# Encoder layer with gated feed-forwards, latent and neighbourhood attention, gated embedding

A Trainium2 kernel in Tile, and a series of changes to it. Each change is traced through the code, then its result is given.

The kernel unrolls every weight product into a list `grans`. A unit gives granules of a few K tiles, and a `Block` gives `Plain` granules and pairs of `SevenA` and `SevenB` granules that trade eight products for seven. `convert` loads weights ahead into `R` tiles and splits them into high and low float32r parts in the tags `W0` to `W5`, and TensorE accumulates three products per pair of operands in PSUM tags of one bank each. Attention steps and the later parts of evacuations are queued with `at` and run after the matmuls of their step. Every tag of `mem` and `psum` has one slot, so a tile can be written only when every read of the tag's earlier tile is done. Tile derives the semaphores, and the Python list `free` decides which `W` tags may be drawn.

## The inputs

The reference program's inputs, by name, type and shape:

~~~text
x: float32 [1, 256, 2048]
p: float32 [1, 1, 256, 256]
ffn1_norm: float32 [1, 2048]
ffn1_w_gate: float32 [1, 2048, 5632]
ffn1_w_up: float32 [1, 2048, 5632]
ffn1_w_down: float32 [1, 5632, 2048]
mix_norm: float32 [1, 2048]
w_in: float32 [1, 2048, 8256]
q_a_norm: float32 [1, 512]
w_uq: float32 [1, 512, 1536]
kv_a_norm: float32 [1, 512]
w_ukv: float32 [1, 512, 2048]
na_rpb: float32 [1, 8, 15, 31]
w_branch_a: float32 [1, 1024, 2048]
w_branch_b: float32 [1, 1024, 2048]
w_out: float32 [1, 2048, 2048]
ffn2_norm: float32 [1, 2048]
ffn2_w_gate: float32 [1, 2048, 5632]
ffn2_w_up: float32 [1, 2048, 5632]
ffn2_w_down: float32 [1, 5632, 2048]
pl_norm: float32 [1, 2048]
w_pl: float32 [1, 256, 2048]
w_pl_gate: float32 [1, 2048, 2048]
final_norm: float32 [2048]
~~~

## The kernel

This version passes the check below. Parts that the changes do not touch are left out, as marked.

~~~python
from contextlib import ExitStack
import concourse.bass as bass
import concourse.tile as tile
from concourse import mybir
from concourse._compat import with_exitstack
F32 = mybir.dt.float32
F32R = mybir.dt.float32r
I32 = mybir.dt.int32
AF = mybir.ActivationFunctionType
ALU = mybir.AluOpType
AX = mybir.AxisListType
P = 128
T = 256
D = 2048
FF = 5632
NC_FF = FF // 512
EPS = 1e-6
PARTS = ((0, 4), (4, 8), (8, 11))
SEVEN = {2, 4, 6}
MLA_SCALE = 192 ** -0.5
NA_SCALE = 128 ** -0.5
@with_exitstack
def encoder_kernel(ctx, tc, x, p, ffn1_norm, ffn1_w_gate, ffn1_w_up, ffn1_w_down, mix_norm, w_in,
# ... lines 24 to 28 left out
    cst = ctx.enter_context(tc.tile_pool(name="cst", bufs=1))
    act = ctx.enter_context(tc.tile_pool(name="act", bufs=1))
    mem = ctx.enter_context(tc.tile_pool(name="mem", bufs=1))
    tmp = ctx.enter_context(tc.tile_pool(name="tmp", bufs=2))
    psum = ctx.enter_context(tc.tile_pool(name="psum", bufs=1, space=bass.MemoryType.PSUM))
    V, S, G, PE = nc.vector, nc.scalar, nc.gpsimd, nc.tensor
    count = [0]
    def nm(s):
        count[0] += 1
        return f"{s}_{count[0]}"
    XPLACE = [("X0", 0), ("X0", 1), ("X2", 0), ("X3", 0), ("X4", 0), ("X3", 1), ("X6", 0), ("X7", 0)]
    HPLACE = [("H0", 0), ("H0", 1), ("H1", 0), ("H4", 0), ("H2", 0), ("H4", 1), ("H3", 0), ("H5", 0)]
    MPLACE = [("X4", 0), ("X4", 1), ("X6", 0), ("H1", 0), ("X7", 0), ("H1", 1), ("H2", 0), ("H4", 0)]
    APART = ["H2", "W4", "W5", "H3"]
    def piece(tag, shape, dt=F32):
        return mem.tile(shape, dt, tag=tag, name=nm(tag))
    seven_on = [False]
    turn = {"acc": 0, "side": 0, "raw": 0, "block": 0}
    def psum_tile(i):
        return psum.tile([P, 512], F32, tag=f"B{i}", name=nm(f"B{i}"))
    def bank():
        if seven_on[0]:
            turn["block"] += 1
            return psum_tile((0, 1, 2, 1, 2)[turn["block"] - 1])
        turn["side"] += 1
        return psum_tile(4 + turn["side"] % 4)
    def acc_bank():
        turn["acc"] += 1
        return psum_tile((turn["acc"] - 1) % 4)
    def raw_piece(shape):
        turn["raw"] += 1
        return piece(f"R{turn['raw'] % 3}", shape)
    grans = []
    tasks = {}
    step = [0]
    free = [f"W{i}" for i in range(6)]
    def at(d, fn):
        tasks.setdefault(step[0] + d, []).append(fn)
    def split(hi, lo, r):
        S.copy(hi, r)
        V.tensor_tensor(out=lo, in0=r, in1=hi.bitcast(F32), op=ALU.subtract)
    def triple(o, x, hi, lo, start, stop):
        xh, xl = x
        PE.matmul(o, xl, hi, start=start, stop=False)
        PE.matmul(o, xh, hi, start=False, stop=False)
        PE.matmul(o, xh, lo, start=False, stop=stop)
    class Unit:
        def __init__(self, src, K, N, xop, evac, by_token=False, xtile=None):
            self.src, self.K, self.N, self.xop, self.evac, self.by_token = src, K, N, xop, evac, by_token
            self.xtile = xtile or (lambda kt, t: tuple(a[:, t * P:t * P + P] for a in xop(kt)))
            self.per = 1024 // N
            self.load = 2 * self.per if N == 512 else self.per
            self.raw = self.ps = None
            self.kept = []
            self.early = not grans
            if self.early:
                self.load = 2
            for k0 in range(0, K, self.per):
                grans.append(Granule(self, k0, min(self.per, K - k0)))
    class Granule:
        pool = 4
        def __init__(self, u, k0, nk):
            self.u, self.k0, self.nk = u, k0, nk
            self.apart = u.by_token and k0 // nk > 3
            self.need = 0 if self.apart else 1
            self.tags = []
        def conv(self):
            u, k0, nk = self.u, self.k0, self.nk
            if k0 % u.load == 0:
                n = min(u.load, u.K - k0)
                if u.early and k0 < 12:
                    if k0 % 4 == 0:
                        u.space = piece(f"H{k0 // 4}", [P, 4, u.N])
                    u.raw = u.space[:, k0 % 4:k0 % 4 + 2, :]
                else:
                    u.raw = raw_piece([P, n, u.N])
                nc.sync.dma_start(u.raw, u.src(k0, n))
            r = u.raw[:, k0 % u.load:k0 % u.load + nk, :]
            both = piece(APART[k0 // nk - 4], [P, 2, nk, u.N], F32R) if self.apart else \
                piece(self.tags[0], [P, 2, nk, u.N], F32R)
            self.hi, self.lo = both[:, 0], both[:, 1]
            split(self.hi, self.lo, r)
        def matmuls(self):
            u, k0, nk, hi, lo = self.u, self.k0, self.nk, self.hi, self.lo
            if k0 == 0:
                u.ps = [acc_bank() for _ in range(2 if u.N == 512 else 1)]
# ... lines 115 to 137 left out
    def unit(*a, **k):
        Unit(*a, **k)
    class Block:
        def __init__(self, srcs, form, n, done):
            self.srcs, self.form, self.done = srcs, form, done
            self.q = {}
            self.begun = set()
            self.last = max(i for i in SEVEN if i < n)
            for i in range(n):
                if i in SEVEN:
                    grans.append(SevenA(self, i))
                    grans.append(SevenB(self, i))
                else:
                    grans.append(Plain(self, i, i == n - 1))
# ... lines 152 to 160 left out
        def late(self):
            q = self.q
            def first():
# ... lines 164 to 166 left out
                V.tensor_tensor(out=self.w, in0=q[3], in1=self.w, op=ALU.add)
            def rest():
                self.done(self.u, self.w, self.v, self.c)
            return first, rest
        def load(self, i, raw):
            for w in range(2):
                d = raw[:, 2 * w:2 * w + 2, :]
                nc.sync.dma_start(d if w == 0 else d[:, ::-1, :], self.srcs[w](2 * i, 2))
# ... lines 175 to 179 left out
    class Pair:
        pool, need = 6, 2
        def __init__(self, blk, i, end=False):
            self.blk, self.i, self.end, self.tags = blk, i, end, []
        def hilo(self, n):
            self.hi = piece(self.tags[0], [P, n, 512], F32R)
            self.lo = piece(self.tags[1], [P, n, 512], F32R)
    raws = {}
    class Plain(Pair):
        def conv(self):
            raw = raw_piece([P, 4, 512])
            self.blk.load(self.i, raw)
            self.hilo(4)
            split(self.hi, self.lo, raw)
# ... lines 194 to 205 left out
        def conv(self):
            raw = raw_piece([P, 4, 512])
            raws[id(self.blk), self.i] = raw
            self.blk.load(self.i, raw)
            self.hilo(3)
            split(self.hi, self.lo, raw[:, 0:3, :])
            V.tensor_tensor(out=raw[:, 0:4:3, :], in0=raw[:, 0:3:2, :],
                            in1=raw[:, 3:4, :].to_broadcast([P, 2, 512]), op=ALU.add)
            V.tensor_tensor(out=raw[:, 2, :], in0=raw[:, 0, :], in1=raw[:, 2, :], op=ALU.add)
            V.tensor_tensor(out=raw[:, 1, :], in0=raw[:, 2, :], in1=raw[:, 1, :], op=ALU.add)
# ... lines 216 to 221 left out
        def conv(self):
            raw = raws.pop((id(self.blk), self.i))
            self.hilo(4)
            split(self.hi[:, 0:4:3, :], self.lo[:, 0:4:3, :], raw[:, 0:4:3, :])
            split(self.hi[:, 1:3, :], self.lo[:, 1:3, :], raw[:, 1:3, :])
# ... lines 227 to 233 left out
    def rows(w, c0, N=512):
        def src(k0, nk):
            return w[k0 * P:(k0 + nk) * P, c0:c0 + N].rearrange("(k p) n -> p k n", p=P)
        return src
    ident = cst.tile([P, P], F32, name="ident")
    G.memset(ident, 1.0)
    G.affine_select(out=ident, in_=ident, pattern=[[1, P]], compare_op=ALU.is_equal,
                    fill=0.0, base=0, channel_multiplier=-1)
    grow = cst.tile([72, P], F32, name="grow")
    warm = cst.tile([P, 1], F32, name="warm")
    S.activation(warm, ident[:, 0:1], AF.Sigmoid)
    h = act.tile([P, 2, D], F32, name="h")
# ... lines 246 to 255 left out
    cosT = cst.tile([P, 2, 32], F32, name="cosT")
    sinT = cst.tile([P, 2, 32], F32, name="sinT")
    G.dma_start(cosT, rope_cos.rearrange("(t p) d -> p t d", p=P))
    G.dma_start(sinT, rope_sin.rearrange("(t p) d -> p t d", p=P))
    gT = cst.tile([P, 72], F32, name="gT")
    def gains(a, b):
        gps = bank()
        PE.transpose(gps[:, 0:b], grow[0:b, :], ident[0:b, 0:b])
        V.tensor_copy(gT[:, a:b], gps[:, a:b])
    window = cst.tile([P, 64], F32, name="window")
    def make_window():
        G.memset(window, 0.0)
        for r in range(2):
            q = window[64 * r:64 * r + 64, :]
            G.affine_select(out=q[:, 0:48], in_=q[:, 0:48], pattern=[[1, 48]],
                            compare_op=ALU.is_ge, fill=-1e30, base=-55, channel_multiplier=1)
            G.affine_select(out=q[:, 16:64], in_=q[:, 16:64], pattern=[[-1, 48]],
                            compare_op=ALU.is_ge, fill=-1e30, base=54, channel_multiplier=-1)
    def split_bank(ps, dst, j, gc):
        hi = dst[:, 0, 2 * j:2 * j + 2, :]
        lo = dst[:, 1, 2 * j:2 * j + 2, :]
        if gc is None:
            S.copy(hi, ps.rearrange("p (k t) -> p k t", k=2))
            V.tensor_tensor(out=lo, in0=ps.rearrange("p (k t) -> p k t", k=2), in1=hi.bitcast(F32), op=ALU.subtract)
            return
        for k in range(2):
            g = gT[:, gc + 2 * j + k:gc + 2 * j + k + 1]
            S.activation(hi[:, k, :], ps[:, k * T:k * T + T], AF.Copy, scale=g)
        for k in range(2):
            g = gT[:, gc + 2 * j + k:gc + 2 * j + k + 1]
            pk = ps[:, k * T:k * T + T]
            V.scalar_tensor_tensor(out=lo[:, k, :], in0=pk, scalar=g, in1=hi[:, k, :].bitcast(F32),
                                   op0=ALU.mult, op1=ALU.subtract)
# ... lines 289 to 297 left out
    def sums(a, o):
        def both(out, x, y, op):
            V.tensor_tensor(out=out, in0=x, in1=y, op=op)
        both(o[:, 0, :], a[:, 0, :], a[:, 3, :], ALU.subtract)
        both(o[:, 3, :], a[:, 1, :], a[:, 0, :], ALU.subtract)
        both(o[:, 1, :], o[:, 0, :], a[:, 1, :], ALU.subtract)
        both(o[:, 2, :], a[:, 2, :], o[:, 1, :], ALU.add)
    def plain_tiles(src, i):
        ps = bank()
        for j, (k, t) in enumerate(((0, 1), (0, 0), (1, 0), (1, 1))):
            PE.transpose(ps[:, j * P:j * P + P], src(t, 2 * i + k), ident)
        return ps
    def h_tile(t, kt):
        return h[:, t, kt * P:kt * P + P]
    shared = {}
    def place(where, i):
        tag, half = where[i]
        if i in SEVEN:
            return piece(tag, [P, 2, 8, P], F32R)
        if half == 0:
            shared[tag] = piece(tag, [P, 2, 2, 4, P], F32R)
        return shared[tag][:, half]
    def scaled(o, ps, gc):
        if gc is None:
            S.copy(o, ps)
            return
        for k in range(2):
            S.activation(o[:, k * T:k * T + T], ps[:, k * T:k * T + T], AF.Copy, scale=gT[:, gc + k:gc + k + 1])
    def plain_form(f, ps, gc):
        hi, lo = [f[:, b, 0:4, :].rearrange("p a b -> p (a b)") for b in range(2)]
        scaled(hi, ps, gc)
        if gc is None:
            V.tensor_tensor(out=lo, in0=ps, in1=hi.bitcast(F32), op=ALU.subtract)
            return
        for k in range(2):
            c = slice(k * T, k * T + T)
            V.scalar_tensor_tensor(out=lo[:, c], in0=ps[:, c], scalar=gT[:, gc + k:gc + k + 1],
                                   in1=hi[:, c].bitcast(F32), op0=ALU.mult, op1=ALU.subtract)
    pending = []
    def flush():
        while pending:
            pending.pop()()
    def make_form(where, i, j, src, gc=None, full=False, scratch="Z"):
        ps = plain_tiles(src, j)
        f = place(where, i)
        if i not in SEVEN:
            plain_form(f, ps, gc)
            return f
        flush()
        z = piece(scratch, [P, 8, P])
        c = 0 if full else 1
        scaled(z[:, 0:4, :].rearrange("p a b -> p (a b)"), ps, gc)
        sums(z[:, 0:4, :], z[:, 4:8, :])
        pending.append(lambda: split(f[:, 0, c:8], f[:, 1, c:8], z[:, c:8, :]))
        at(1, flush)
        return f
    def new_forms(n, gname, full):
        for i in sorted((2 * n, 2 * n + 1), key=lambda i: i in SEVEN):
            forms[i] = make_form(XPLACE, i, i, h_tile, gcol[gname] + 2 * i, full)
    zs = []
    def first_form(i):
        ps = plain_tiles(h_tile, i)
        f = forms[i] = place(XPLACE, i)
        if i not in SEVEN:
            plain_form(f, ps, 2 * i)
            return
        if not zs:
            zs.append(piece("Z", [P, 4, 4, P]))
        z = zs[0][:, i // 2]
        scaled(z.rearrange("p a b -> p (a b)"), ps, 2 * i)
        split(f[:, 0, 0:4], f[:, 1, 0:4], z)
    def more_form(i):
        e = tmp.tile([P, 4, P], F32, tag="pt", name=nm("e"))
        sums(zs[0][:, i // 2], e)
        at(1, lambda: split(forms[i][:, 0, 4:8], forms[i][:, 1, 4:8], e))
    def first_tile(kt, t):
        f = forms[kt // 2]
        n = ((1, 0), (2, 3))[kt % 2][t]
        return f[:, 0, n, :], f[:, 1, n, :]
    def form_of(table):
        def form(i):
            f = table[i]
            return lambda n: (f[:, 0, n, :], f[:, 1, n, :])
        return form
    def narrow_x(kt):
        f = forms[kt // 2]
        return [f[:, b, 1::-1, :] if kt % 2 == 0 else f[:, b, 2:4, :] for b in range(2)]
    def square_sum(src, o):
        j = tmp.tile([P, 512], F32, tag="s", name=nm("sq"))
        S.activation(j, src, AF.Square, accum_out=o)
    def small(shape, dt=F32, tag=None):
        return cst.tile(shape, dt, tag=tag or nm("c"), name=nm("sm"))
# ... lines 390 to 409 left out
    def rstd_of(ss, n):
        z = small([P, 2], tag="rz")
        V.tensor_scalar(out=z, in0=ss, scalar1=1.0 / n, scalar2=EPS, op0=ALU.mult, op1=ALU.add)
        return rsqrt(z, 2)
# ... lines 414 to 429 left out
        def f():
            stat_chunk(phase, n)
            if n == 3:
                stat_done(phase)
        at(d, f)
    def tmps(tag):
        return [tmp.tile([P, 512], F32, tag=tag, name=nm(tag)) for _ in range(2)]
    def added(n, nxt, full=True):
        def done(c11, c12, c21, c22):
            for k, t, o in ((n, 0, c11), (n, 1, c21), (n + 1, 0, c12), (n + 1, 1, c22)):
# ... lines 440 to 453 left out
            def tr(j):
                i = 2 * m + j
                hidden[i] = make_form(HPLACE, i, j, lambda t, kt: a[t][:, kt * P:kt * P + P])
# ... lines 457 to 469 left out
        def gate_evac(ps):
            at(4, lambda: gate_late(ps))
# ... lines 472 to 494 left out
    def mixer():
        M = {}
        lat = {}
        def hold():
            for w in ("W4", "W5"):
                free.remove(w)
        def loose():
            free.extend(("W4", "W5"))
        def latents(c11, c12, c21, c22):
            r = rstd["mix"]
            def tr(which, place, z):
                lat[which] = piece(place, [P, 2, 4, T], F32R)
                transpose_chunk(z, lat[which], gcol[which])
                ss = small([P, 2], tag="lss" + which)
                for t in range(2):
                    square_sum(z[t], ss[:, t:t + 1])
                rstd[which] = rstd_of(ss, 512)
            for d, (which, place, z) in enumerate((("kva", "H0", (c11, c21)), ("qa", "H2", (c12, c22)))):
                for t in range(2):
                    V.tensor_scalar(out=z[t], in0=z[t], scalar1=r[:, t:t + 1], scalar2=None, op0=ALU.mult)
                at(1 + 2 * d, lambda which=which, place=place, z=z: tr(which, place, z))
        def lop(which):
            def f(kt):
                d = lat[which]
                return d[:, 0, kt, :], d[:, 1, kt, :]
            return f
        def rope(dst, src, t, heads, w1, w2):
            x1, x2 = src[:, :, 0:32], src[:, :, 32:64]
            c = cosT[:, t, :][:, None, :].to_broadcast([P, heads, 32])
            s = sinT[:, t, :][:, None, :].to_broadcast([P, heads, 32])
            V.tensor_tensor(out=dst[:, :, 0:32], in0=x1, in1=c, op=ALU.mult)
            V.tensor_tensor(out=w1, in0=x2, in1=s, op=ALU.mult)
            V.tensor_tensor(out=dst[:, :, 32:64], in0=x2, in1=c, op=ALU.mult)
            V.tensor_tensor(out=w2, in0=x1, in1=s, op=ALU.mult)
            V.tensor_tensor(out=dst[:, :, 0:32], in0=dst[:, :, 0:32], in1=w1, op=ALU.subtract)
            V.tensor_tensor(out=dst[:, :, 32:64], in0=dst[:, :, 32:64], in1=w2, op=ALU.add)
        def kr_evac(ps):
            krT = tmp.tile([64, T], F32, tag="s", name=nm("krT"))
            V.tensor_copy(krT, ps[0][0:64, 0:T])
            def tr1():
                r = rstd["mix"]
                b = bank()
                for t in range(2):
                    PE.transpose(b[:, t * 64:t * 64 + 64], krT[:, t * P:t * P + P], ident[0:64, 0:64])
                kr = []
                for t in range(2):
                    z = tmp.tile([P, 1, 64], F32, tag="s", name=nm("krz"))
                    V.tensor_scalar(out=z[:, 0, :], in0=b[:, t * 64:t * 64 + 64], scalar1=r[:, t:t + 1], scalar2=None,
                                    op0=ALU.mult)
                    o = tmp.tile([P, 2, 64], F32, tag="pt", name=nm("kro"))
                    w = small([P, 2, 32], tag="krw")
                    rope(o[:, 0:1, :], z, t, 1, w[:, 0:1, :], w[:, 1:2, :])
                    V.tensor_copy(o[:, 1, :], o[:, 0, :])
                    kr.append(o)
                def tr2():
                    hold()
                    M["qk_r"] = piece("W5", [P, 6, T])
                    G.memset(M["qk_r"][64:128, 4, :], 0.0)
                    G.memset(M["qk_r"][0:64, 5, :], 0.0)
                    b2 = bank()
                    for t in range(2):
                        PE.transpose(b2[:, t * P:t * P + P], kr[t].rearrange("p a d -> p (a d)"), ident)
                    V.tensor_copy(M["qk_r"][0:64, 4, :], b2[0:64, 0:T])
                    V.tensor_copy(M["qk_r"][64:128, 5, :], b2[64:128, 0:T])
                at(2, tr2)
            at(1, tr1)
        def ukv_evac(u):
            def f(ps):
                if u == 0:
                    M["knv"] = [piece(w, [P, 8, 256]) for w in ("H5", "Z")]
                    M["knT"] = piece("W4", [P, 8, T])
                for t in range(2):
                    o = M["knv"][t][:, 2 * u:2 * u + 2, :]
                    S.activation(o, ps[t].rearrange("p (a b) -> p a b", a=2), AF.Copy, scale=rstd["kva"][:, t:t + 1])
                def tr():
                    b = bank()
                    for j in range(2):
                        for t in range(2):
                            PE.transpose(b[:, j * T + t * P:j * T + t * P + P], M["knv"][t][:, 2 * u + j, 0:P], ident)
                    V.tensor_copy(M["knT"][:, 2 * u:2 * u + 2, :], b.rearrange("p (a b) -> p a b", a=2))
                at(1, tr)
            return f
        def uq_evac(u):
            def f(ps):
                if u == 0:
                    M["q"] = [piece(w, [P, 1536]) for w in ("H3", "H4")]
                    M["qnT"] = piece("H0", [P, 8, T])
                for t in range(2):
                    S.activation(M["q"][t][:, u * 512:u * 512 + 512], ps[t], AF.Copy, scale=rstd["qa"][:, t:t + 1])
                if u == 2:
                    q3 = [q.rearrange("p (h d) -> p h d", d=192) for q in M["q"]]
                    def qn(j):
                        def g():
                            b = bank()
                            for k in range(2):
                                for t in range(2):
                                    PE.transpose(b[:, k * T + t * P:k * T + t * P + P], q3[t][:, 2 * j + k, 0:P], ident)
                            S.copy(M["qnT"][:, 2 * j:2 * j + 2, :], b.rearrange("p (a b) -> p a b", a=2))
                        return g
                    qr = []
                    def rp():
                        for t in range(2):
                            o = tmp.tile([P, 8, 64], F32, tag="s", name=nm("qro"))
                            w = tmp.tile([P, 2, 8, 32], F32, tag="pt", name=nm("qrw"))
                            rope(o, q3[t][:, :, P:192], t, 8, w[:, 0], w[:, 1])
                            qr.append(o)
                    def rt():
                        for j in range(2):
                            b = bank()
                            for k in range(2):
                                for t in range(2):
                                    v = qr[t].rearrange("p h d -> p (h d)")
                                    PE.transpose(b[:, k * T + t * P:k * T + t * P + P],
                                                 v[:, (2 * j + k) * P:(2 * j + k + 1) * P], ident)
                            V.tensor_copy(M["qk_r"][:, 2 * j:2 * j + 2, :], b.rearrange("p (a b) -> p a b", a=2))
                    at(1, rp)
                    for j in range(4):
                        at(1 + j, qn(j))
                    at(4, rt)
                    mla_attention(6)
            return f
        def softmax_pair(holder, key, kind):
            src = holder[key]
            v3 = src.rearrange("p (a b) -> p a b", a=2)
            mx = small([P, 2], tag="mx" + str(key))
            V.tensor_reduce(out=mx, in_=v3, axis=AX.X, op=ALU.max)
            nb = small([P, 2], tag="nb" + str(key))
            sc = MLA_SCALE if kind == "mla" else 1.0
            V.tensor_scalar(out=nb, in0=mx, scalar1=-sc, scalar2=None, op0=ALU.mult)
            def ex():
                sm = small([P, 2], tag="sm" + str(key))
                rc = small([P, 2], tag="rc" + str(key))
                pr = src if kind == "na" else tmp.tile([P, 512], F32, tag="s", name=nm("P"))
                for j in range(2):
                    S.activation(pr[:, j * T:j * T + T], src[:, j * T:j * T + T], AF.Exp, bias=nb[:, j:j + 1],
                                 scale=sc, accum_out=sm[:, j:j + 1])
                V.reciprocal(out=rc, in_=sm)
                for j in range(2):
                    V.tensor_scalar(out=pr[:, j * T:j * T + T], in0=pr[:, j * T:j * T + T], scalar1=rc[:, j:j + 1],
                                    scalar2=None, op0=ALU.mult)
                holder[key] = pr
            at(1, ex)
        def pv_steps(heads, holder, vsl, dst, reverse):
            pts = []
            def B():
                for j in range(2):
                    b = bank()
                    for kt in range(2):
                        for t in range(2):
                            PE.transpose(b[:, kt * T + t * P:kt * T + t * P + P],
                                         holder[t][:, j * T + kt * P:j * T + kt * P + P], ident)
                    pt = tmp.tile([P, 2, T], F32, tag="pt", name=nm("PT"))
                    if reverse:
                        V.tensor_copy(pt.rearrange("p k (a b) -> p (k a) b", b=64),
                                      b.rearrange("p (a b) -> p a b", b=64)[:, :, ::-1])
                    else:
                        S.copy(pt, b.rearrange("p (a b) -> p a b", a=2))
                    pts.append(pt)
            def C():
                b = bank()
                for j in range(2):
                    for kt in range(2):
                        PE.matmul(b[:, j * T:j * T + T], vsl(heads[j], kt), pts[j][:, kt, :],
                                  start=(kt == 0), stop=(kt == 1))
                b3 = b.rearrange("p (a b) -> p a b", a=2)
                sel = slice(heads[0], heads[1] + 1, heads[1] - heads[0])
                if reverse:
                    S.copy(M["nq"][:, sel, :], b3)
                    return
                hi, lo = dst[0][:, sel, :], dst[1][:, sel, :]
                S.copy(hi, b3)
                V.tensor_tensor(out=lo, in0=b3, in1=hi.bitcast(F32), op=ALU.subtract)
            return B, C
        def mla_attention(d0):
            def start():
                M["ob"] = [piece(w, [P, 8, T], F32R) for w in ("H2", "H4")]
            at(d0, start)
            def run(pair, d):
                holder = {}
                heads = [4 * (pair // 2) + pair % 2 + 2 * j for j in range(2)]
                def A(t):
                    def g():
                        b = bank()
                        c = slice(t * P, t * P + P)
                        for j in range(2):
                            hd = heads[j]
                            PE.matmul(b[:, j * T:j * T + T], M["qnT"][:, hd, c], M["knT"][:, hd, :], start=True, stop=False)
                            PE.matmul(b[:, j * T:j * T + T], M["qk_r"][:, hd // 2, c],
                                      M["qk_r"][:, 4 + hd % 2, :], start=False, stop=True)
                        holder[t] = b
                        softmax_pair(holder, t, "mla")
                    return g
                at(d, A(0))
                at(d + 1, A(1))
                def rest():
                    B, C = pv_steps(heads, holder, lambda hd, kt: M["knv"][kt][:, hd, P:256], M["ob"], False)
                    B()
                    at(1, C)
                at(d + 3, rest)
            for pair in range(4):
                run(pair, d0 + 4 * pair)
            at(d0 + 17, loose)
        def na_qk_evac(which, u, place):
            def f(ps):
                r = rstd["mix"]
                if u == 0:
                    M[which] = piece(place, [P, 8, T])
                z = tmps("t")
                for t in range(2):
                    V.tensor_scalar(out=z[t], in0=ps[t], scalar1=r[:, t:t + 1], scalar2=None, op0=ALU.mult)
                def tr():
                    for j in range(2):
                        b = bank()
                        for k in range(2):
                            for t in range(2):
                                PE.transpose(b[:, k * T + t * P:k * T + t * P + P],
                                             z[t][:, (2 * j + k) * P:(2 * j + k + 1) * P], ident)
                        o = M[which][:, 4 * u + 2 * j:4 * u + 2 * j + 2, :]
                        if which == "nq":
                            V.tensor_copy(o.rearrange("p h (a b) -> p (h a) b", b=64),
                                          b.rearrange("p (a b) -> p a b", b=64)[:, :, ::-1])
                        else:
                            S.copy(o, b.rearrange("p (a b) -> p a b", a=2))
                at(1, tr)
            return f
        def values(c11, c12, c21, c22):
            M["nv"] = piece("H5", [P, 2, 1024])
            for t, u, c in ((0, 0, c11), (1, 0, c21), (0, 1, c12), (1, 1, c22)):
                S.activation(M["nv"][:, t, u * 512:u * 512 + 512], c, AF.Copy, scale=rstd["mix"][:, t:t + 1])
            na_attention(10)
        def na_attention(d0):
            def bias():
                hold()
                M["bias"] = [piece(w, [P, 8, 4, 64]) for w in ("W4", "W5")]
                for r in range(4):
                    bt = M["bias"][r // 2][64 * (r % 2):64 * (r % 2) + 64]
                    for i in range(4):
                        G.dma_start(bt[:, :, i, :],
                                    bass.AP(tensor=na_rpb.tensor, offset=na_rpb.offset + (7 - r + i) * 31 + 15 - 63,
                                            ap=[[1, 64], [465, 8], [1, 64]]))
            def masked():
                for t in range(2):
                    q = M["bias"][t].rearrange("p a i c -> p (a i) c")
                    V.tensor_tensor(out=q, in0=q, in1=window[:, None, :].to_broadcast([P, 32, 64]), op=ALU.add)
            at(9, masked)
            at(1, bias)
            def end():
                loose()
                M["oa"] = [piece(w, [P, 8, T], F32R) for w in ("H3", "H5")]
                split(*M["oa"], M["nq"])
            at(d0 + 17, end)
            def run(pair, d):
                holder = {}
                heads = [2 * pair, 2 * pair + 1]
                def A(t):
                    def g():
                        b = bank()
                        c = slice(t * P, t * P + P)
                        for j in range(2):
                            hd = 2 * pair + j
                            PE.matmul(b[:, j * T:j * T + T], M["nq"][:, hd, c], M["nk"][:, hd, :], start=True, stop=True)
                        s = tmp.tile([P, 512], F32, tag="s", name=nm("P"))
                        V.scalar_tensor_tensor(out=s, in0=b, scalar=NA_SCALE,
                                               in1=M["bias"][t][:, 2 * pair:2 * pair + 2].rearrange("p a i c -> p (a i c)"),
                                               op0=ALU.mult, op1=ALU.add)
                        holder[t] = s
                        softmax_pair(holder, t, "na")
                    return g
                at(d, A(0))
                at(d + 1, A(1))
                def rest():
                    B, C = pv_steps(heads, holder, lambda hd, kt: M["nv"][:, kt, hd * P:hd * P + P], None, True)
                    B()
                    at(1, C)
                at(d + 3, rest)
            for pair in range(4):
                run(pair, d0 + 4 * pair)
        def yb_evac(n):
            def f(ps):
                if n == 0:
                    M["yb"] = [piece(w, [P, D]) for w in ("H0", "Z")]
                for t in range(2):
                    S.copy(M["yb"][t][:, n * 512:n * 512 + 512], ps[t])
            return f
        def times_yb(n, t, s):
            y = M["yb"][t][:, n * 512:n * 512 + 512]
            V.tensor_tensor(out=y, in0=y, in1=s, op=ALU.mult)
        def gb_evac(n):
            def f(ps):
                s = tmps("t")
                for t in range(2):
                    S.activation(s[t], ps[t], AF.Sigmoid, scale=rstd["mix"][:, t:t + 1])
                    times_yb(n, t, s[t])
            return f
        def four(n, c11, c12, c21, c22):
            return (n, 0, c11), (n, 1, c21), (n + 1, 0, c12), (n + 1, 1, c22)
# ... lines 791 to 796 left out
        def ga_done(n):
            def done(*c):
                w = piece("H2" if n == 0 else "H4", [P, 4, 512])
                for i, (k, t, o) in enumerate(four(n, *c)):
                    S.activation(w[:, i, :], o, AF.Sigmoid, scale=rstd["mix"][:, t:t + 1])
# ... lines 802 to 805 left out
            def f(ps):
                a = tmps("t")
                for t in range(2):
                    V.tensor_tensor(out=a[t], in0=ps[t], in1=M["sga", n, t], op=ALU.mult)
                for t in range(2):
                    V.tensor_tensor(out=a[t], in0=a[t], in1=M["yb"][t][:, n * 512:n * 512 + 512], op=ALU.add)
                def tr():
                    for j in sorted((0, 1), key=lambda j: 2 * n + j in SEVEN):
                        mixed[2 * n + j] = make_form(MPLACE, 2 * n + j, j, lambda t, kt: a[t][:, kt * P:kt * P + P],
                                                     scratch="X0")
                at(1, tr)
            return f
        def oop(key):
            def f(kt):
                o = M[key]
                return o[0][:, kt, :], o[1][:, kt, :]
            return f
        wi = w_in[0]
        x = form_of(forms)
        def joint(w, c0, c1, form, done):
            Block([rows(w, c0), rows(w, c1)], form, 8, done)
        def plain(c0, evac):
            unit(rows(wi, c0), 16, 512, None, evac, xtile=first_tile)
# ... lines 829 to 850 left out
    def embedding():
        E = {}
        def start():
# ... lines 854 to 857 left out
            E["hg"] = [piece(w, [P, D]) for w in ("H0", "H1")]
        def ptr():
            E["pT"] = piece("H5", [P, 2, 2, T], F32R)
            b = bank()
# ... lines 862 to 871 left out
            def f(ps):
                E["s", n] = tmps("t")
                for t in range(2):
                    S.activation(E["s", n][t], ps[t], AF.Sigmoid, scale=rstd["pl"][:, t:t + 1])
            return f
        def gained(n, t):
            c = slice(n * 512, n * 512 + 512)
            V.tensor_tensor(out=E["hg"][t][:, c], in0=h[:, t, c], in1=E["fg"][:, c], op=ALU.mult)
        def pl_evac(n):
            def f(ps):
                a = E["s", n]
                c = slice(n * 512, n * 512 + 512)
                for t in range(2):
                    V.tensor_tensor(out=a[t], in0=ps[t], in1=a[t], op=ALU.mult)
                def add():
                    for t in range(2):
                        hs = h[:, t, c]
                        V.tensor_tensor(out=hs, in0=hs, in1=a[t], op=ALU.add)
                def rest():
                    stat_chunk("fin", n)
                def gain():
                    for t in range(2):
                        gained(n, t)
                    if n == 2:
                        s3 = small([P, 2])
                        V.tensor_reduce(out=s3, in_=stats["fin"][:, :, 0:3], axis=AX.X, op=ALU.add)
                        E["s3"] = small([P, 2])
                        V.tensor_scalar(out=E["s3"], in0=s3, scalar1=D * EPS, scalar2=None, op0=ALU.add)
                at(1, add)
                at(2, rest)
                at(4, gain)
# ... lines 903 to 908 left out
        def last_gate_evac(ps, t):
            s = tmp.tile([P, 512], F32, tag="s", name=nm("s"))
            sq = tmp.tile([P, 512], F32, tag="pt", name=nm("sq"))
# ... lines 912 to 929 left out
            for i in range(4):
                c = slice(512 * i, 512 * i + 512)
                if i == 3:
                    V.scalar_tensor_tensor(out=hg[:, c], in0=h[:, t, c], scalar=r, in1=E["fg"][:, c],
                                           op0=ALU.mult, op1=ALU.mult)
                elif i == 1:
                    S.activation(hg[:, c], hg[:, c], AF.Copy, scale=r)
                else:
                    V.tensor_scalar(out=hg[:, c], in0=hg[:, c], scalar1=r, scalar2=None, op0=ALU.mult)
                nc.sync.dma_start(o[:, c], hg[:, c])
        def pop(kt):
            return E["pT"][:, 0, kt, :], E["pT"][:, 1, kt, :]
        E["start"], E["ptr"] = start, ptr
        wg, wp = w_pl_gate[0], w_pl[0]
        Block([rows(wg, 0), rows(wg, 512)], form_of(forms), 8, gates)
        unit(rows(wp, 0), 2, 512, pop, pl_evac(0))
        unit(rows(wp, 512), 2, 512, pop, pl_evac(1))
        unit(rows(wg, 1024), 16, 512, None, gate_evac(2), xtile=first_tile)
        unit(rows(wp, 1536), 2, 512, pop, last_pl_evac)
        unit(rows(wp, 1024), 2, 512, pop, pl_evac(2))
        unit(rows(wg, 1536), 16, 512, None, last_gate_evac, by_token=True, xtile=first_tile)
        return E
    ffn("ffn1", ffn1_w_gate[0], ffn1_w_up[0], ffn1_w_down[0], "mix")
    mixer()
    ffn("ffn2", ffn2_w_gate[0], ffn2_w_up[0], ffn2_w_down[0], "pl")
    first_pl = len(grans)
    E = embedding()
    tasks.setdefault(first_pl, []).append(E["start"])
    tasks.setdefault(first_pl + 1, []).append(lambda: at(1, E["ptr"]))
    todo = [0]
    def convert():
        while todo[0] < len(grans):
            e = grans[todo[0]]
            if e.need:
                can = [w for w in free if int(w[1]) < e.pool]
                if len(can) < e.need:
                    return
                e.tags = can[:e.need]
                for w in e.tags:
                    free.remove(w)
            elif todo[0] > step[0] + 3:
                return
            e.conv()
            todo[0] += 1
            if step[0] < 0:
                return
    idle = bank()
    for _ in range(18):
        PE.transpose(idle[:, 0:P], ident, ident)
    gains(0, 16)
    step[0] = -1
    first_form(0)
    for _ in range(14):
        PE.transpose(idle[:, 0:P], ident, ident)
    for a, b in ((256, 512), (512, 1024), (1024, 1536)):
        convert()
        nc.sync.dma_start(h[:, :, a:b], xr[:, :, a:b])
        if a == 256:
            first_form(1)
    def late_stat(n):
        def f():
            stat_chunk("ffn1", n)
            if n == 3:
                stat_done("ffn1")
        return f
    for i in range(2, 8):
        tasks.setdefault(i - 2, []).append(lambda i=i: first_form(i))
    for n in range(4):
        tasks.setdefault(6 + n, []).append(late_stat(n))
    for i in SEVEN:
        tasks.setdefault(4 + i, []).append(lambda i=i: more_form(i))
    tasks.setdefault(14, []).append(lambda: gains(16, 72))
    tasks.setdefault(15, []).append(make_window)
    for g, e in enumerate(grans):
        step[0] = g
        ends = isinstance(e, Plain) and e.end
        if g > 5 and not ends:
            convert()
        if g == 0:
            nc.sync.dma_start(h[:, :, 1536:2048], xr[:, :, 1536:2048])
        seven_on[0] = isinstance(e, Pair)
        more = e.matmuls()
        if ends:
            for fn in tasks.pop(g, []):
                fn()
            more[0]()
            convert()
            more[1]()
        for fn in tasks.pop(g, []):
            fn()
        if g <= 5:
            convert()
        free.extend(e.tags)
    assert not tasks, sorted(tasks)
_INS = ['x', 'p', 'ffn1_norm', 'ffn1_w_gate', 'ffn1_w_up', 'ffn1_w_down', 'mix_norm', 'w_in',
        'q_a_norm', 'w_uq', 'kv_a_norm', 'w_ukv', 'na_rpb', 'w_branch_a', 'w_branch_b', 'w_out',
        'ffn2_norm', 'ffn2_w_gate', 'ffn2_w_up', 'ffn2_w_down', 'pl_norm', 'w_pl', 'w_pl_gate',
        'final_norm']
_OUTS = [((1, 256, 2048), 'float32')]
# ... lines 1029 to 1033 left out
def kernel(**inputs):
    import numpy as _np
    import concourse.bacc as _bacc
    import concourse.tile as _tile
    from concourse import mybir as _mybir
    from concourse.bass_utils import run_bass_kernel_spmd as _run
    nc = _bacc.Bacc("TRN2", target_bir_lowering=False, num_devices=1)
    arrays, args = {}, []
    data = [(name, _np.ascontiguousarray(inputs[name])) for name in _INS]
    cos, sin = _rope_tables(_np)
    data += [("rope_cos", cos), ("rope_sin", sin)]
    for name, a in data:
        arrays[f"in_{name}_dram"] = a
        args.append(nc.dram_tensor(f"in_{name}_dram", a.shape, _mybir.dt.from_np(a.dtype), kind="ExternalInput").ap())
    for i, (shape, dtype) in enumerate(_OUTS):
        dt = _mybir.dt.from_np(_np.dtype(dtype))
        args.append(nc.dram_tensor(f"out_{i}_dram", shape, dt, kind="ExternalOutput").ap())
# ... lines 1051 to 1055 left out
~~~

## The check

Each version is built for the chip and then run in the instruction-level simulator with its race detector on. The run must end, and the outputs must be finite and agree with the reference within bounds. A version can fail by a data race (a PSUM bank conflict among them), a semaphore race, a deadlock, NaN or inf, wrong values, a read of memory that it has not written, or a refusal by the build. The simulator fills memory that was never written with NaN and refuses most reads of bytes that still belong to an earlier tile. Tile gives a tile its slot at its first write; tiles of one tag take their slots in the order in which the code first writes them, while other ready work may be reordered; a deadlock over slots is found when the kernel is built.

## Change 1, to the kernel above

~~~diff
--- before.py
+++ after.py
@@ -38,7 +38,7 @@
         return f"{s}_{count[0]}"
     XPLACE = [("X0", 0), ("X0", 1), ("X2", 0), ("X3", 0), ("X4", 0), ("X3", 1), ("X6", 0), ("X7", 0)]
     HPLACE = [("H0", 0), ("H0", 1), ("H1", 0), ("H4", 0), ("H2", 0), ("H4", 1), ("H3", 0), ("H5", 0)]
-    MPLACE = [("X4", 0), ("X4", 1), ("X6", 0), ("H1", 0), ("X7", 0), ("H1", 1), ("H2", 0), ("H4", 0)]
+    MPLACE = [("X6", 0), ("X6", 1), ("H2", 0), ("H1", 0), ("X7", 0), ("H1", 1), ("H3", 0), ("H4", 0)]
     APART = ["H2", "W4", "W5", "H3"]
     def piece(tag, shape, dt=F32):
         return mem.tile(shape, dt, tag=tag, name=nm(tag))
@@ -76,7 +76,7 @@
         def __init__(self, src, K, N, xop, evac, by_token=False, xtile=None):
             self.src, self.K, self.N, self.xop, self.evac, self.by_token = src, K, N, xop, evac, by_token
             self.xtile = xtile or (lambda kt, t: tuple(a[:, t * P:t * P + P] for a in xop(kt)))
-            self.per = 1024 // N
+            self.per = min(1024 // N, 8)
             self.load = 2 * self.per if N == 512 else self.per
             self.raw = self.ps = None
             self.kept = []
~~~

The change gives four of the eight `mixed` forms other places in `MPLACE` and caps `per` at 8, so that a 64-column unit becomes two granules. Two things are to be checked: whether `X6`, `H2` and `H3` have had every read of their earlier tiles issued when `place`'s new tiles are first written, and whether the 64-column unit's granules form one accumulation and leave later `at` steps in order.

`tr` builds `mixed[2 * n + j]` one step after `f`, the evacuation of chunk n. Entries 0 and 1 take the halves of `X6` at n = 0. The kernel writes its new `X4` tile at that same call, and every unit or Block over `forms` reads forms 4 and 6 alike, so no reader of the old `X6` is left. `H2` holds the gates that `ga_done` made for chunks 0 and 1; `f` reads the last of them at n = 1, two steps before entry 2 is written. `H3` holds `M["oa"][0]`, last read by the matmuls of chunk 3, which are issued before that chunk's `f`.

For N = 64, `1024 // N` is 16, so `per` and `load` become 8 and `k0` takes 0 and 8. Only `if k0 == 0:` takes a bank, so both granules share one `u.ps`; each loads its own raw tile, because `k0 % u.load` is 0 twice. `at` counts from `step[0]` and `first_pl` is `len(grans)`, so later steps move by one together.

Verdict: it passes the check.

Result: the version passed the check.

## Change 2, to the kernel above

~~~diff
--- before.py
+++ after.py
@@ -262,15 +262,6 @@
         gps = bank()
         PE.transpose(gps[:, 0:b], grow[0:b, :], ident[0:b, 0:b])
         V.tensor_copy(gT[:, a:b], gps[:, a:b])
-    window = cst.tile([P, 64], F32, name="window")
-    def make_window():
-        G.memset(window, 0.0)
-        for r in range(2):
-            q = window[64 * r:64 * r + 64, :]
-            G.affine_select(out=q[:, 0:48], in_=q[:, 0:48], pattern=[[1, 48]],
-                            compare_op=ALU.is_ge, fill=-1e30, base=-55, channel_multiplier=1)
-            G.affine_select(out=q[:, 16:64], in_=q[:, 16:64], pattern=[[-1, 48]],
-                            compare_op=ALU.is_ge, fill=-1e30, base=54, channel_multiplier=-1)
     def split_bank(ps, dst, j, gc):
         hi = dst[:, 0, 2 * j:2 * j + 2, :]
         lo = dst[:, 1, 2 * j:2 * j + 2, :]
@@ -721,7 +712,7 @@
             M["nv"] = piece("H5", [P, 2, 1024])
             for t, u, c in ((0, 0, c11), (1, 0, c21), (0, 1, c12), (1, 1, c22)):
                 S.activation(M["nv"][:, t, u * 512:u * 512 + 512], c, AF.Copy, scale=rstd["mix"][:, t:t + 1])
-            na_attention(10)
+            na_attention(8)
         def na_attention(d0):
             def bias():
                 hold()
@@ -732,17 +723,15 @@
                         G.dma_start(bt[:, :, i, :],
                                     bass.AP(tensor=na_rpb.tensor, offset=na_rpb.offset + (7 - r + i) * 31 + 15 - 63,
                                             ap=[[1, 64], [465, 8], [1, 64]]))
-            def masked():
-                for t in range(2):
-                    q = M["bias"][t].rearrange("p a i c -> p (a i) c")
-                    V.tensor_tensor(out=q, in0=q, in1=window[:, None, :].to_broadcast([P, 32, 64]), op=ALU.add)
-            at(9, masked)
+                for r in range(4):
+                    q = M["bias"][r // 2][64 * (r % 2):64 * (r % 2) + 64].rearrange("p a i c -> p (a i) c")
+                    G.affine_select(out=q[:, :, 0:48], in_=q[:, :, 0:48], pattern=[[0, 32], [1, 48]],
+                                    compare_op=ALU.is_ge, fill=-1e30, base=-55, channel_multiplier=1)
+                    G.affine_select(out=q[:, :, 16:64], in_=q[:, :, 16:64], pattern=[[0, 32], [-1, 48]],
+                                    compare_op=ALU.is_ge, fill=-1e30, base=54, channel_multiplier=-1)
             at(1, bias)
-            def end():
-                loose()
-                M["oa"] = [piece(w, [P, 8, T], F32R) for w in ("H3", "H5")]
-                split(*M["oa"], M["nq"])
-            at(d0 + 17, end)
+            at(d0 + 17, loose)
+            M["oa"] = [M["nq"].bitcast(F32R), M["nk"].bitcast(F32R)]
             def run(pair, d):
                 holder = {}
                 heads = [2 * pair, 2 * pair + 1]
@@ -999,7 +988,6 @@
     for i in SEVEN:
         tasks.setdefault(4 + i, []).append(lambda i=i: more_form(i))
     tasks.setdefault(14, []).append(lambda: gains(16, 72))
-    tasks.setdefault(15, []).append(make_window)
     for g, e in enumerate(grans):
         step[0] = g
         ends = isinstance(e, Plain) and e.end
~~~

The change masks `M["bias"]` with `G.affine_select` in place of `window`, starts neighbourhood attention two steps earlier, and makes `M["oa"]` bitcast views of `nq` and `nk` instead of split copies. Two things are to be checked: whether the tiles behind `M["oa"]` keep their slots against `MPLACE`'s tiles until `oop`'s last read, and whether `pv_steps` puts the high part and the remainder into those two views.

`M["oa"]` now names the tiles of `nq` and `nk`, which live until the last `oop` matmul. The Trainium skill (SBUF — State Buffer) gives about 208 KiB per partition; 22 `mem` tags of 8 KiB, `h` and `tmp` take 204, so both tiles lie in printed tags. During the attention `forms`, `ob`, `nv`, `yb`, `bias` and weights fill all but `H1` and `H3`.

`MPLACE` gives entry 3 `("H1", 0)`, built after chunk 1. Its first write, `S.copy(o, ps)`, needs the one `H1` slot, held until chunks 2 and 3 have read `M["oa"]`. `W0` to `W3` carry chunk 2's four granules; chunk 3's weights are split by `S.copy(hi, r)` behind the blocked copy, and the kernel's `tc.manual_schedule()` (in the lines left out) keeps ScalarE's queue in the order written. Copy waits for slot, slot for matmuls, matmuls for that queue: the build deadlocks.

`pv_steps` still returns under `if reverse:`, so `nk` keeps keys instead of the remainder. Those wrong values would need a run, and the build stops first.

Verdict: it deadlocks.

Result: the version deadlocked.

~~~text
DeadlockException: Deadlock detected!
Tile H1_1457_9211 (needed by I-9212, InstTensorCopy from kernel.py::313) is waiting for a slot of tag 'H1' of pool 'mem' (bufs=1); all of that tag's slots are held by H1_925_5962.
Tile R1_1478_9340 (needed by I-9341, InstDMACopy from kernel.py::174) is waiting for a slot of tag 'R1' of pool 'mem' (bufs=1); all of that tag's slots are held by R1_1461_9226.
If the tiles on a line above must be live at the same time, raise bufs= for their tag or give some of them another tag.
  line 1039, in kernel: with _tile.TileContext(nc) as tc:
~~~

## Change 3, to the kernel above

~~~diff
--- before.py
+++ after.py
@@ -693,7 +693,7 @@
                 at(d + 3, rest)
             for pair in range(4):
                 run(pair, d0 + 4 * pair)
-            at(d0 + 17, loose)
+            at(d0 + 18, loose)
         def na_qk_evac(which, u, place):
             def f(ps):
                 r = rstd["mix"]
@@ -742,7 +742,7 @@
                 loose()
                 M["oa"] = [piece(w, [P, 8, T], F32R) for w in ("H3", "H5")]
                 split(*M["oa"], M["nq"])
-            at(d0 + 17, end)
+            at(d0 + 18, end)
             def run(pair, d):
                 holder = {}
                 heads = [2 * pair, 2 * pair + 1]
@@ -766,7 +766,7 @@
                     B, C = pv_steps(heads, holder, lambda hd, kt: M["nv"][:, kt, hd * P:hd * P + P], None, True)
                     B()
                     at(1, C)
-                at(d + 3, rest)
+                at(d + 4, rest)
             for pair in range(4):
                 run(pair, d0 + 4 * pair)
         def yb_evac(n):
~~~

The change runs `rest` of the neighbourhood attention one step later, together with its `end` and the latent attention's `loose`. Two things are to be checked: whether `B` reads a pair's two probability tiles of tag `"s"` before the next pair's `A(0)` writes one, and whether `convert` and the next `hold` still find the `W` tags they need with `W4` and `W5` returned a step later.

`na_attention` queues its steps pair by pair, and `tasks` keeps that order. Step d + 4 therefore holds `rest` of one pair ahead of `A(0)` of the next. `ex` is issued at d + 1 and d + 2; `B` then issues eight transposes, which read both `"s"` tiles, before `A(0)` writes a new one. The last `C` is at d0 + 17, ahead of `end` at d0 + 18.

`Granule` has `pool = 4`, so units draw only `W0` to `W3`, and a `Pair` can take its two tags there. Latent attention makes its last six `bank()` calls from d0 + 12 to d0 + 16, two of them at d0 + 12. Under a `Pair` the tuple has five entries, so the Block of `values` starts after d0 + 12; its eleven granules reach d0 + 23, and `hold()` follows `loose` at d0 + 18.

A Block with `ga_done` that ended by step 27 would meet more than five `bank()` calls of this attention or, right behind `values`, hold `W4` and `W5` when `hold()` removes them. Up to there the units behind `values` therefore have four or eight granules, and each starts at one of the steps 1, 5, up to 25, 29. The units that read `M["oa"]`, which start past 27 in the kernel, start at 29 or beyond, after `end` at 28.

Verdict: it passes the check.

Result: the version passed the check.
